# A change to a kernel

A Trainium2 kernel in raw Bass. Each change is traced through the code before it is run; then its result is given, and at the end why.

## The inputs

From the reference program:

~~~python
D_MODEL = 1024
BATCH = 1
SEQ = 2048
DEPTH = 1
CHUNK = 64
N_META = 16
PREFIX_LEN = 128
HEAD_DIM = 64
A_HEADS = 8
A_KV_HEADS = 2
A_GROUP = A_HEADS // A_KV_HEADS
WINDOW = 128
WINDOW_CHUNKS = WINDOW // CHUNK
B_HEADS = 8
Q_BLOCK = 128
D_MIX = (A_HEADS + B_HEADS) * HEAD_DIM
N_BUCKETS = 32
MAX_DISTANCE = 128
N_GROUPS = 4
EXPERTS_PER_GROUP = 8
N_EXPERTS = N_GROUPS * EXPERTS_PER_GROUP
TOP_K_IN_GROUP = 2
D_EXPERT = 512
MOE_BLOCK = 128
LN_EPS = 1e-5
DN_ALPHA = (2 * DEPTH) ** 0.25
DN_BETA = (8 * DEPTH) ** -0.25
N_IN = 2 * A_HEADS * 0 + A_HEADS * HEAD_DIM + 2 * A_KV_HEADS * HEAD_DIM + 3 * B_HEADS * HEAD_DIM + B_HEADS
kernel_name = "hybrid_swa_sink_fox_hmoe_block"
_drawn_inputs = setup_inputs
def setup_inputs(seed: int = 0) -> dict:
    key = jax.random.key(seed)
    ks = jax.random.split(key, 24)
    f32 = jnp.float32
    def nrm(k, shape, scale):
        return jax.random.normal(k, shape, f32) * scale
    return {
        'x': nrm(ks[0], (BATCH, SEQ, D_MODEL), 1.0),
        'meta': nrm(ks[1], (N_META, D_MODEL), 1.0),
        'ln_in_g': 1.0 + nrm(ks[2], (D_MODEL,), 0.02),
        'ln_in_b': nrm(ks[3], (D_MODEL,), 0.02),
        'rel_bias': nrm(ks[4], (N_BUCKETS, A_HEADS), 0.5),
        'w_in': nrm(ks[5], (DEPTH, D_MODEL, N_IN), D_MODEL ** -0.5),
        'b_f': jnp.linspace(1.0, 6.0, B_HEADS, dtype=f32)[None, :] + nrm(ks[6], (DEPTH, B_HEADS), 0.1),
        'sinks': nrm(ks[7], (DEPTH, A_HEADS), 0.5),
        'w_o': nrm(ks[8], (DEPTH, D_MIX, D_MODEL), D_MIX ** -0.5 * DN_BETA),
        'ln1_g': 1.0 + nrm(ks[9], (DEPTH, D_MODEL), 0.02),
        'ln1_b': nrm(ks[10], (DEPTH, D_MODEL), 0.02),
        'w_rg': nrm(ks[11], (DEPTH, D_MODEL, N_GROUPS), D_MODEL ** -0.5),
        'b_rg': nrm(ks[12], (DEPTH, N_GROUPS), 0.01),
        'w_re': nrm(ks[13], (DEPTH, D_MODEL, N_EXPERTS), D_MODEL ** -0.5),
        'b_re': nrm(ks[14], (DEPTH, N_EXPERTS), 0.01),
        'w_e_gate': nrm(ks[15], (DEPTH, N_EXPERTS, D_MODEL, D_EXPERT), D_MODEL ** -0.5),
        'w_e_up': nrm(ks[16], (DEPTH, N_EXPERTS, D_MODEL, D_EXPERT), D_MODEL ** -0.5),
        'w_e_down': nrm(ks[17], (DEPTH, N_EXPERTS, D_EXPERT, D_MODEL), D_EXPERT ** -0.5 * DN_BETA),
        'ln2_g': 1.0 + nrm(ks[18], (DEPTH, D_MODEL), 0.02),
        'ln2_b': nrm(ks[19], (DEPTH, D_MODEL), 0.02),
    }
def setup_inputs(seed=0):
    import zlib
    import numpy as np
    out = dict(_drawn_inputs(seed))
    spreads = {}
    factors = {'meta': 8.022,
     'sinks': 64.0,
     'b_rg': 7.108,
     'b_re': 19.711,
     'ln2_g': 8.469,
     'ln2_b': 8.271}
    for name, (base, spread) in spreads.items():
        noise = np.random.default_rng([zlib.crc32(name.encode()), seed]).standard_normal(out[name].shape)
        drawn = base * np.exp(spread * noise) if base else spread * noise
        out[name] = __import__('jax').numpy.asarray(drawn.astype(out[name].dtype))
    for name, factor in factors.items():
        out[name] = (out[name] * factor).astype(out[name].dtype)
    return out
~~~

## The kernel

This version passes the check below. Parts that the changes do not touch are left out, as marked.

~~~python
from contextlib import ExitStack
import concourse.bass as bass
from concourse import mybir
ALU = mybir.AluOpType
ACT = mybir.ActivationFunctionType
AX = mybir.AxisListType
F32 = mybir.dt.float32
F32R = mybir.dt.float32r
I32 = mybir.dt.int32
U32 = mybir.dt.uint32
P = 128
D = 1024
KT = D // P
SEQ = 2048
META = 16
TOK = SEQ + META
TILES = SEQ // P
HD = 64
A_HEADS = 8
A_KV = 2
# ... lines 21 to 29 left out
N_GROUPS = 4
PER_GROUP = 8
N_EXPERTS = N_GROUPS * PER_GROUP
D_EXPERT = 512
# ... lines 34 to 43 left out
def wait(engine, sem, value):
    if isinstance(value, int) and value <= 0:
        return
    engine.wait_ge(sem, value)
# ... lines 48 to 52 left out
    def sb(self, name, shape, dt=F32):
        return self.ctx.enter_context(self.nc.sbuf_tensor(f"{self.phase}_{name}", shape, dt))
    def ps(self, name, shape, dt=F32):
        return self.ctx.enter_context(self.nc.psum_tensor(f"{self.phase}_{name}", shape, dt))
    def sem(self, name):
        self.cleared.append(self.nc.alloc_semaphore(name=f"{self.phase}_{name}"))
        return self.cleared[-1]
# ... lines 60 to 65 left out
def row_broadcast(ap, parts):
    return bass.AP(ap.tensor, ap.offset, [[0, parts]] + [list(x) for x in ap.ap])
def phase_project(nc, sems, ident, t, gates):
    with ExitStack() as ctx:
        m = Space(nc, ctx, "proj", sems)
        gain = m.sb("gain", [P, D])
        shift = m.sb("shift", [P, D])
# ... lines 73 to 84 left out
        GW = GROUP_CHUNKS * P
        w_raw = m.sb("w_raw", [P, 2, KT, GW])
        w_hi = m.sb("w_hi", [P, 2, KT, GW], F32R)
        w_lo = m.sb("w_lo", [P, 2, KT, GW], F32R)
# ... lines 89 to 101 left out
        const_in = m.sem("const_in")
# ... lines 103 to 105 left out
        w_in = [m.sem(f"w_in{i}") for i in range(2)]
# ... lines 107 to 116 left out
        w_high = m.sem("w_high")
        w_split = m.sem("w_split")
# ... lines 119 to 167 left out
            def body(sb, first, last):
                for g in range(GROUPS):
                    if g + 1 < GROUPS:
                        load_w(sb, g + 1)
                    elif not last:
                        load_w(sb + 1, 0)
                    if g < 4 and not last:
                        load_x(tile_slot(sb + 1, g), x_rows(sb + 1, g), P)
# ... lines 176 to 227 left out
        def _(act):
# ... lines 229 to 236 left out
            def norm(tile, rows):
                n, slot, use = tile
                x, nm = xt[0:rows, slot], nmean[0:rows, slot:slot + 1]
                act.wait_ge(x_in[slot], 16 * (use + 1))
                wait(act, h_ready, n - 1)
                nc.scalar.activation(junk[0:rows], x, ACT.Copy, scale=-1.0 / D, accum_out=nm).then_inc(averaged, 1)
                act.wait_ge(averaged, n + 1)
                nc.scalar.activation(junk[0:rows], x, ACT.Square, bias=nm,
                                     accum_out=ssq[0:rows, slot:slot + 1]).then_inc(squared, 1)
                act.wait_ge(squared, n + 1)
                nc.scalar.activation(std[0:rows, slot:slot + 1], ssq[0:rows, slot:slot + 1], ACT.Sqrt,
                                     scale=1.0 / D, bias=eps[0:rows, :]).then_inc(rooted, 1)
# ... lines 249 to 303 left out
        def _(dve):
# ... lines 305 to 309 left out
            def norm(tile, rows):
                n, slot, use = tile
                dve.wait_ge(rooted, n + 1)
                nc.vector.reciprocal(rstd[0:rows, slot:slot + 1], std[0:rows, slot:slot + 1]).then_inc(scaled, 1)
                wait(dve, h_stored[slot], 16 * (use if slot else use - 1))
                wait(dve, transposed, n - 1)
                nc.vector.scalar_tensor_tensor(out=hrow[0:rows, slot], in0=xt[0:rows, slot],
                                               scalar=nmean[0:rows, slot:slot + 1], in1=gain[0:rows],
                                               op0=ALU.add, op1=ALU.mult).then_inc(normed, 1)
                dve.wait_ge(scaled, n + 1)
                dve.wait_ge(normed, n + 1)
                nc.vector.scalar_tensor_tensor(out=hrow[0:rows, slot], in0=hrow[0:rows, slot],
                                               scalar=rstd[0:rows, slot:slot + 1], in1=shift[0:rows],
                                               op0=ALU.mult, op1=ALU.add).then_inc(h_ready, 1)
# ... lines 324 to 368 left out
        def _(pe):
# ... lines 370 to 377 left out
            def products(out, whi, wlo, hhi, hlo):
                for k in range(KT):
                    nc.tensor.matmul(out, whi[:, k], hhi[:, k], start=k == 0, stop=False)
                    nc.tensor.matmul(out, whi[:, k], hlo[:, k], start=False, stop=False)
                    last = nc.tensor.matmul(out, wlo[:, k], hhi[:, k], start=False, stop=k == KT - 1)
                return last
# ... lines 384 to 387 left out
            def body(sb, first, last):
# ... lines 389 to 391 left out
                def turn_v(vi, c):
                    pe.wait_ge(chunk_out, CPS * sb + c + 1)
                    wait(pe, v_ready, 5 * sb + vi)
                    for j in range(4):
                        done = nc.tensor.transpose(ps_v[:, j * P:(j + 1) * P], vT[:, vi % 2, j * P:(j + 1) * P], ident[:])
                    done.then_inc(v_turned, 1)
                pe.wait_ge(hT_split, 1 + 4 * (sb + 1))
                for c in range(CPS):
# ... lines 400 to 408 left out
                    if first and (c in meta_chunks or c == CHUNKS):
                        i = meta_chunks.index(c) if c != CHUNKS else 10
                        done = products(ps_meta[:, i * META:(i + 1) * META], whi, wlo, mT_hi[:], mT_lo[:])
# ... lines 412 to 419 left out
                if first:
# ... lines 421 to 425 left out
                    for i in range(4):
                        done = nc.tensor.transpose(ps_v[0:META, i * P:(i + 1) * P],
# ... lines 428 to 447 left out
def phase_window(nc, sems, ident, t, gates):
    with ExitStack() as ctx:
        m = Space(nc, ctx, "win", sems)
        PREV = META + CHUNK
        SPAN = PREV + P
# ... lines 453 to 513 left out
        summed = m.sem("summed")
# ... lines 515 to 528 left out
        def is_tile(n, number):
            return isinstance(n, int) and n == number
        def before(n, slot, use):
            return n - 1, 1 - slot, use if slot else use - 1
        def after(n, slot, use):
            return n + 1, 1 - slot, use + 1 if slot else use
# ... lines 535 to 539 left out
        def _(sp):
# ... lines 541 to 554 left out
            def load(n, slot, use):
                if not is_tile(n, TILES - 1):
                    load_queries(*after(n, slot, use))
                wait(sp, pv_used, 2 * (n - 1))
                sp.dma_start(v_cur[:, slot], t["v"][bass.ds(META + n * P, P), 0:A_KV * HD]).then_inc(v_in[slot], 16)
                sp.dma_start(v_prev[0:META, slot], t["v"][0:META, 0:A_KV * HD]).then_inc(v_in[slot], 16)
                start = 0 if is_tile(n, 0) else n * P - CHUNK
                sp.dma_start(v_prev[META:PREV, slot],
                             t["v"][bass.ds(META + start, CHUNK), 0:A_KV * HD]).then_inc(v_in[slot], 16)
# ... lines 564 to 596 left out
        def _(act):
# ... lines 598 to 621 left out
            def copy_outputs(n, slot, use):
                for kv in range(A_KV):
                    act.wait_ge(pv_used, 2 * n + kv + 1)
                    wait(act, o_turned, 2 * n - 1 + kv)
                    nc.scalar.activation(oT[0:HD, kv], ps_o[kv][0:HD], ACT.Copy).then_inc(oT_out, 1)
# ... lines 627 to 649 left out
        def _(dve):
# ... lines 651 to 663 left out
            for kv in range(A_KV):
                dve.wait_ge(k_high, 2 * (kv + 1))
                for (src, dst), (_, high) in zip(windows(kv, k_lo), windows(kv, k_hi)):
                    nc.vector.tensor_tensor(dst, src, high.bitcast(F32), ALU.subtract).then_inc(k_split, 1)
            def queries_low(n, slot, use):
                dve.wait_ge(q_high, n + 1)
                nc.vector.tensor_tensor(q_two[HD:P, slot], q_raw[HD:P, slot], q_two[HD:P, slot].bitcast(F32),
                                        ALU.subtract).then_inc(q_split, 1)
            def add_bias(n, slot, use, half):
# ... lines 673 to 687 left out
                if half == 1:
                    wait(dve, sink_exp, n - 1)
                    nc.vector.tensor_tensor(gap[:, slot], sink[:], top[:, slot], ALU.subtract).then_inc(gapped, 1)
# ... lines 691 to 694 left out
            def sums(n, slot, use):
                dve.wait_ge(probs, A_HEADS * (n + 1))
                dve.wait_ge(sink_exp, n + 1)
                nc.vector.tensor_tensor(inv[:, slot], total[:, slot], esink[:, slot], ALU.add).then_inc(summed, 1)
                dve.wait_ge(summed, n + 1)
# ... lines 700 to 713 left out
            nc.vector.tensor_tensor(forget[:], fa[:], fm[:], ALU.subtract).then_inc(dstep, 1)
# ... lines 715 to 739 left out
        def _(pe):
# ... lines 741 to 744 left out
            def scores(n, slot, use):
                pe.wait_ge(q_split, n + 1)
                for h in range(A_HEADS):
# ... lines 748 to 752 left out
                    done = nc.tensor.matmul(out, q_two[:, slot, h], window_of(k_lo, kv, n), start=False, stop=True)
                    if h % 2:
                        done.then_inc(s_done, 1)
            def turn(n, slot, use, i):
# ... lines 757 to 760 left out
                for j, h in enumerate(heads):
                    out = ps_pT[:, i % 2, j * P:(j + 1) * P]
                    if i % 2 == 0:
                        done = nc.tensor.transpose(out[0:PREV], s[:, slot, h, 0:PREV], ident[:])
                    else:
                        done = nc.tensor.transpose(out, s[:, slot, h, PREV:SPAN], ident[:])
                done.then_inc(p_turned, 1)
            def values(n, slot, use, kv):
# ... lines 769 to 773 left out
                cols = slice(kv * HD, (kv + 1) * HD)
                nc.tensor.matmul(ps_o[kv][0:HD], v_prev[0:PREV, slot, cols], pT[0:PREV, 2 * kv], start=True, stop=False)
                nc.tensor.matmul(ps_o[kv][0:HD], v_cur[:, slot, cols], pT[:, 2 * kv + 1], start=False, stop=True
                                 ).then_inc(pv_used, 1)
            def turn_back(n, slot, use):
                for kv in range(A_KV):
                    pe.wait_ge(oT_out, 2 * n + kv + 1)
                    for j in range(4):
                        done = nc.tensor.transpose(ps_o[kv][:, j * P:(j + 1) * P], oT[:, kv, j * P:(j + 1) * P], ident[:])
                    done.then_inc(o_turned, 1)
# ... lines 784 to 790 left out
            def body(n, slot, use):
                scores(n, slot, use)
                if not is_tile(n, 0):
                    if not is_tile(n, 1):
                        turn_back(*before(*before(n, slot, use)))
                    attend(*before(n, slot, use))
                if is_tile(n, TILES - 1):
                    turn_back(*before(n, slot, use))
                    attend(n, slot, use)
                    turn_back(n, slot, use)
# ... lines 801 to 817 left out
def phase_forget(nc, sems, ident, t):
    with ExitStack() as ctx:
# ... lines 820 to 824 left out
        S_BANKS, T_BANKS = 3, 3
        P_SLOTS = 4
# ... lines 827 to 883 left out
        summed = m.sem("summed")
# ... lines 885 to 912 left out
        def _(sp):
            def body(pair, last):
                for u in range(2):
                    head = 2 * pair + u
                    row = u * HD + pair * P
                    cols = bass.ds(A_KV * HD + row, HD)
# ... lines 919 to 927 left out
                    if isinstance(pair, int) and head == 0:
                        sp.wait_ge(v_tail, 1)
                    sp.dma_start(v_raw[:, 0:TILES], t["v"][0:SEQ, cols].rearrange("(b p) d -> p b d", p=P)
                                 ).then_inc(v_in, 16)
                    sp.dma_start(v_raw[0:META, TILES], t["v"][SEQ:TOK, cols]).then_inc(v_in, 16)
                    wait(sp, biased, CHS * (pair - 1) + CHS // 2 * (u + 1) + 1)
                    sp.dma_start(ncum[:, u], row_broadcast(t["ncum"][bass.ds(head, 1), :].squeeze(0), P)
# ... lines 935 to 937 left out
        def _(pool):
# ... lines 939 to 943 left out
            def split_low(pair, u):
                head = 2 * pair + u
                pool.wait_ge(k_high, head + 1)
                nc.gpsimd.tensor_tensor(k_lo[:, u], k_raw[:], k_hi[:, u].bitcast(F32), ALU.subtract).then_inc(k_split, 1)
                pool.wait_ge(k_split, head + 1)
                pool.wait_ge(q_high, head + 1)
                nc.gpsimd.tensor_tensor(q_two[HD:P, u], q_raw[HD:P], q_two[HD:P, u].bitcast(F32),
                                        ALU.subtract).then_inc(q_split, 1)
                pool.wait_ge(q_split, head + 1)
                pool.wait_ge(v_high, head + 1)
                nc.gpsimd.tensor_tensor(v_lo[:, u], v_raw[:], v_hi[:, u].bitcast(F32), ALU.subtract).then_inc(v_split, 1)
# ... lines 955 to 958 left out
            def body(pair, last):
                split_low(pair, 1)
                store(pair, 0)
                if not last:
                    split_low(pair + 1, 0)
                store(pair, 1)
# ... lines 965 to 969 left out
        def _(act):
            def split_high(pair, u):
# ... lines 972 to 974 left out
                nc.scalar.activation(k_hi[:, u], k_raw[:], ACT.Copy).then_inc(k_high, 1)
                act.wait_ge(q_in, 32 * (head + 1))
                nc.scalar.activation(q_two[:, u], q_raw[:], ACT.Copy).then_inc(q_high, 1)
                act.wait_ge(v_in, 32 * (head + 1))
                wait(act, pv_group, GRS * (pair - 1) + GRS // 2 * (u + 1))
                nc.scalar.activation(v_hi[:, u], v_raw[:], ACT.Copy).then_inc(v_high, 1)
            def exponentials(pair, n, piece, first, width):
                slot = n % SLOTS
                if piece == 0:
                    act.wait_ge(maxed, TILES2 * pair + n + 1)
                    wait(act, summed, TILES2 * pair + n + 1 - 2 * SLOTS)
                done = nc.scalar.activation(s[:, slot, first:first + width], s[:, slot, first:first + width], ACT.Exp,
                                            bias=ntop[:, slot:slot + 1], accum_out=total[:, n % (2 * SLOTS), piece:piece + 1])
                done.then_inc(probs, 1)
            def probabilities_high(pair, number, blocks):
                act.wait_ge(p_turned, GRS * pair + number + 1)
                wait(act, pv_group, GRS * pair + number + 1 - P_SLOTS)
                cols = slice(0, len(blocks) * P)
                nc.scalar.activation(pT_hi[:, number % P_SLOTS, cols], ps_pT[number % T_BANKS][:, cols],
                                     ACT.Copy).then_inc(pT_high, 1)
            def copy_output(pair, number):
# ... lines 996 to 1000 left out
                nc.scalar.activation(oT[0:HD, n % 2], ps_o[n % 2][0:HD, 0:P], ACT.Copy).then_inc(oT_out, 1)
# ... lines 1002 to 1018 left out
            nc.scalar.activation(future_r[:], future[:], ACT.Copy).then_inc(masks_ready, 1)
            nc.scalar.activation(ident_r[:], ident[:], ACT.Copy).then_inc(masks_ready, 1)
# ... lines 1021 to 1023 left out
        def _(dve):
# ... lines 1025 to 1045 left out
            def probabilities_low(pair, number, blocks):
                dve.wait_ge(pT_high, GRS * pair + number + 1)
                slot, cols = number % P_SLOTS, slice(0, len(blocks) * P)
                nc.vector.tensor_tensor(pT_lo[:, slot, cols], ps_pT[number % T_BANKS][:, cols],
                                        pT_hi[:, slot, cols].bitcast(F32),
                                        ALU.subtract).then_inc(pT_split, 1)
            def outputs_of(pair, number):
# ... lines 1053 to 1058 left out
                nc.vector.tensor_reduce(inv[:, slot:slot + 1], total[:, n % (2 * SLOTS), 0:len(pieces(n))],
                                        AX.X, ALU.add).then_inc(summed, 1)
                dve.wait_ge(summed, TILES2 * pair + n + 1)
# ... lines 1062 to 1068 left out
            def body(pair, last):
                for _, work in steps():
                    for what, n, (number, *rest) in work:
                        if what == "scores":
                            add_bias(pair, n, number, *rest)
                        else:
                            probabilities_low(pair, number, *rest)
                            outputs_of(pair, number - BACK)
                for number in range(GRS, GRS + BACK):
                    outputs_of(pair, number - BACK)
# ... lines 1079 to 1083 left out
        def _(pe):
            def scores(pair, n, number, key, width):
# ... lines 1086 to 1095 left out
                done = nc.tensor.matmul(bank[:, 0:width], q, k_lo[:, u, key:key + width], start=False,
                                        stop=masked >= key + width)
                if masked < key + width:
                    done = nc.tensor.matmul(bank[:, masked - key:width], ident_r[:],
                                            future_r[:, masked - P * i:key + width - P * i], start=False, stop=True)
                done.then_inc(s_done, 1)
            def turn(pair, n, number, blocks):
# ... lines 1103 to 1105 left out
                for j, (_, key, width) in enumerate(blocks):
                    done = nc.tensor.transpose(ps_pT[number % T_BANKS][0:width, j * P:(j + 1) * P],
                                               s[:, n % SLOTS, key:key + width], ident[:])
                done.then_inc(p_turned, 1)
            def values(pair, number):
# ... lines 1111 to 1119 left out
                for j, (b, _, width) in enumerate(blocks):
# ... lines 1121 to 1125 left out
                    done = nc.tensor.matmul(out, v_lo[0:width, u, b], high, start=False, stop=b == i + 1)
                done.then_inc(pv_group, 1)
# ... lines 1128 to 1133 left out
            def body(pair, last):
                for _, work in steps():
                    for what, n, item in work:
                        if what == "scores":
                            scores(pair, n, *item)
                        else:
                            turn(pair, n, *item)
                            turn_back(pair, item[0] - BACK)
                            values(pair, item[0] - PRODUCTS)
                for number in range(GRS, GRS + BACK):
                    turn_back(pair, number - BACK)
                    values(pair, number - PRODUCTS)
            pe.wait_ge(zeroed, T_BANKS + 1)
            pe.wait_ge(masks_ready, 2)
            head_pairs(pe, body)
def phase_mix(nc, sems, ident, t, logits):
    with ExitStack() as ctx:
        m = Space(nc, ctx, "mix", sems)
# ... lines 1152 to 1158 stand in the diff
        b_router = m.sb("b_router", [P, NR])
        eps = m.sb("eps", [P, 1])
        o = m.sb("o", [P, 2, D])
        h = m.sb("h", [P, 2, D])
        oT_hi = m.sb("oT_hi", [P, 2, KT, P], F32R)
        oT_lo = m.sb("oT_lo", [P, 2, KT, P], F32R)
        r = m.sb("r", [P, 2, D])
        h1 = m.sb("h1", [P, 2, D])
        junk = m.sb("junk", [P, D])
        h1T = m.sb("h1T", [P, KT, P])
        nmean = m.sb("nmean", [P, 2])
        ssq = m.sb("ssq", [P, 2])
        std = m.sb("std", [P, 2])
        rstd = m.sb("rstd", [P, 2])
        ps_oT = m.ps("ps_oT", [P, KT, P])
# ... lines 1174 to 1182 stand in the diff
        h_in = [m.sem(f"h_in{i}") for i in range(2)]
        o_turned = m.sem("o_turned")
        oT_high = m.sem("oT_high")
        oT_split = m.sem("oT_split")
        mixed = m.sem("mixed")
        summed = m.sem("summed")
        averaged = m.sem("averaged")
        squared = m.sem("squared")
# ... lines 1191 to 1197 left out
        routed = m.sem("routed")
        logits_ready = m.sem("logits_ready")
        block = ctx.enter_context(nc.Block())
        def tiles(engine, body):
            body(0, 0, 0)
            body(1, 1, 0)
            with engine.Fori(1, TILES // 2 - 1) as pair:
                body(2 * pair, 0, pair)
# ... lines 1206 to 1233 stand in the diff
            nc.gpsimd.memset(eps[:], EPS).then_inc(eps_ready, 1)
            def store(n, slot, use):
                pool.wait_ge(h1_ready, n + 1)
                pool.dma_start(t["h1"][bass.ds(n * P, P), :], h1[:, slot]).then_inc(h1_stored[slot], 16)
            tiles(pool, store)
            for i in range(2):
# ... lines 1240 to 1248 stand in the diff
                nc.scalar.activation(oT_hi[:, slot], ps_oT[:], ACT.Copy).then_inc(oT_high, 1)
            def norm(n, slot, use):
                nm = nmean[:, slot:slot + 1]
                act.wait_ge(summed, n + 1)
                wait(act, h1_ready, n - 1)
                nc.scalar.activation(junk[:], r[:, slot], ACT.Copy, scale=-1.0 / D, accum_out=nm).then_inc(averaged, 1)
                act.wait_ge(averaged, n + 1)
                nc.scalar.activation(junk[:], r[:, slot], ACT.Square, bias=nm,
                                     accum_out=ssq[:, slot:slot + 1]).then_inc(squared, 1)
                act.wait_ge(squared, n + 1)
                nc.scalar.activation(std[:, slot:slot + 1], ssq[:, slot:slot + 1], ACT.Sqrt,
                                     scale=1.0 / D, bias=eps[:]).then_inc(rooted, 1)
            def copy_h1T(n, slot, use):
                act.wait_ge(h1_turned, n + 1)
                wait(act, routed, n)
# ... lines 1264 to 1283 stand in the diff
            def residual(n, slot, use):
                dve.wait_ge(h_in[slot], 16 * (use + 1))
                dve.wait_ge(mixed, n + 1)
                nc.vector.scalar_tensor_tensor(out=r[:, slot], in0=h[:, slot], scalar=ALPHA, in1=ps_mix[:],
                                               op0=ALU.mult, op1=ALU.add).then_inc(summed, 1)
            def norm(n, slot, use):
                dve.wait_ge(rooted, n + 1)
                nc.vector.reciprocal(rstd[:, slot:slot + 1], std[:, slot:slot + 1]).then_inc(scaled, 1)
                wait(dve, h1_stored[slot], 16 * use)
                wait(dve, h1_turned, n - 1)
                nc.vector.scalar_tensor_tensor(out=h1[:, slot], in0=r[:, slot], scalar=nmean[:, slot:slot + 1],
                                               in1=gain[:], op0=ALU.add, op1=ALU.mult).then_inc(normed, 1)
                dve.wait_ge(scaled, n + 1)
                dve.wait_ge(normed, n + 1)
                nc.vector.scalar_tensor_tensor(out=h1[:, slot], in0=h1[:, slot], scalar=rstd[:, slot:slot + 1],
                                               in1=shift[:], op0=ALU.mult, op1=ALU.add).then_inc(h1_ready, 1)
            def keep_logits(n, slot, use):
# ... lines 1301 to 1316 stand in the diff
        def _(pe):
            def turn_o(n, slot, use):
                pe.wait_ge(o_in[slot], 16 * (use + 1))
                wait(pe, oT_split, n)
# ... lines 1321 to 1357 stand in the diff
LEAST_PAIRS = 2 * SEQ // P // 2
def phase_route(nc, sems, ident, t, logits, route):
    with ExitStack() as ctx:
        m = Space(nc, ctx, "route", sems)
        T, G, E, X = TILES, N_GROUPS, PER_GROUP, N_EXPERTS
        left_g = m.sb("left_g", [P, G])
        left_x = m.sb("left_x", [P, X])
        before = m.sb("before", [P, P])
# ... lines 1366 to 1418 left out
        def _(pool):
# ... lines 1420 to 1435 left out
            constant(nc.gpsimd.affine_select(out=before[:], in_=ones[:], compare_op=ALU.is_gt, fill=0.0, base=0,
# ... lines 1437 to 1441 left out
            for i in range(2):
                pool.wait_ge(rows_ready, i + 1)
                for n in range(T):
                    pool.indirect_dma_start(out=t["row_token"], out_offset=bass.IndirectOffsetOnAxis(
                        ap=route["row"][i][:, n:n + 1], axis=0), in_=(token, second)[i][:, n:n + 1], in_offset=None
# ... lines 1447 to 1455 left out
        def _(dve):
# ... lines 1457 to 1473 left out
            v.tensor_tensor(gcand[:], gl, wide(gmax[:], G), ALU.subtract).then_inc(to_exp, 1)
# ... lines 1475 to 1477 left out
            then(v.tensor_scalar(hide[:], group[:], 1.0, -NEG, ALU.subtract, ALU.mult))
            for g in range(G):
                cols = slice(g * E, (g + 1) * E)
                v.tensor_tensor(el[:, :, cols], xl[:, :, cols], group[:, :, g:g + 1].to_broadcast([P, T, E]), ALU.mult)
            then(v.memset(first[:], 0.0))
            for g in range(G):
                cols = slice(g * E, (g + 1) * E)
                last = v.tensor_tensor(el[:, :, cols], el[:, :, cols], hide[:, :, g:g + 1].to_broadcast([P, T, E]), ALU.add)
# ... lines 1486 to 1496 left out
            v.tensor_tensor(den[:], top[1][:], top[0][:], ALU.subtract).then_inc(to_exp, 1)
# ... lines 1498 to 1500 left out
            then(v.tensor_tensor(route["gate"][0][:], den[:], gweight[:], ALU.mult))
            then(v.tensor_tensor(route["gate"][1][:], route["gate"][0][:], ratio[:], ALU.mult))
# ... lines 1503 to 1509 left out
            then(v.tensor_tensor(blocks[:], ends[:], blocks[:], ALU.subtract))
# ... lines 1511 to 1513 left out
            for i in range(2):
                then(v.tensor_tensor(cand[:], place[:], pick[i][:], ALU.mult))
                then(v.tensor_reduce(row_f[:], cand[:], AX.X, ALU.add))
                v.tensor_copy(route["row"][i][:], row_f[:]).then_inc(rows_ready, 1)
# ... lines 1518 to 1521 left out
            v.tensor_copy(route["expert"][:, 0:ROWS], expert_f[:])
            v.memset(route["expert"][:, ROWS:], 0)
            v.memset(route["fresh"][:, ROWS:], 0)
            v.memset(route["tokens"][:, ROWS:], float(NOBODY))
            v.memset(route["codes"][:, ROWS:], float(NOBODY))
            v.memset(route["fresh"][:, 0:1], 1)
            then(v.tensor_tensor(route["fresh"][:, 1:ROWS], expert_f[:, 1:ROWS], expert_f[:, 0:ROWS - 1], ALU.not_equal))
            then(v.tensor_scalar(pairs_i[:], ends[0:1, X - 1:X], float(1 - 2 * LEAST_PAIRS), None, ALU.add))
            then(v.tensor_scalar(route["more_pairs"][:], pairs_i[:], 1, None, ALU.arith_shift_right))
            dve.wait_ge(tok_turned, 1)
            codes = route["codes"][:, 0:ROWS]
            then(v.tensor_copy(codes, ps_tok[:, 0:ROWS]))
            then(v.tensor_scalar(route["tokens"][:, 0:ROWS], codes, float(SEQ), float(-SEQ), ALU.is_ge, ALU.mult))
            then(v.tensor_tensor(route["tokens"][:, 0:ROWS], route["tokens"][:, 0:ROWS], codes, ALU.add))
        @block.tensor
        def _(pe):
# ... lines 1538 to 1540 left out
            nc.tensor.matmul(ps_rank[:].rearrange("p t x -> p (t x)"), before[:], flat, start=True, stop=True)
# ... lines 1542 to 1545 left out
def phase_experts(nc, sems, ident, t, route):
    with ExitStack() as ctx:
        m = Space(nc, ctx, "moe", sems)
        DT = D_EXPERT // P
        RING = 4
        w_raw = m.sb("w_raw", [P, KT, 2, D_EXPERT])
        d_raw = m.sb("d_raw", [P, DT, D])
        w_hi = m.sb("w_hi", [P, RING, 2 * D_EXPERT], F32R)
        w_lo = m.sb("w_lo", [P, RING, 2 * D_EXPERT], F32R)
# ... lines 1555 to 1612 left out
        def block_pairs(engine, body):
            more = engine.value_load(route["more_pairs"][0:1, 0:1], min_val=0, max_val=ROWS // 2 - LEAST_PAIRS)
# ... lines 1615 to 1623 left out
        def is_block(b, number):
            return isinstance(b, int) and b == number
        def before(b, slot, use):
            return b - 1, 1 - slot, use if slot else use - 1
        def after(b, slot, use):
            return b + 1, 1 - slot, use + 1 if slot else use
        @block.sync
        def _(sp):
            def look_up(b):
                return (sp.value_load(route["expert"][0:1, bass.ds(b, 1)], min_val=0, max_val=N_EXPERTS - 1),
                        sp.value_load(route["fresh"][0:1, bass.ds(b, 1)], min_val=0, max_val=1))
            def fetch_gate_up(b):
                expert, fresh = look_up(b)
                for half in range(2):
                    ks = slice(half * KT // 2, (half + 1) * KT // 2)
                    wait(sp, *gu_count(b - 1, KT // 2 * (half + 1) - 1))
                    wait(sp, *gu_count(b - 1, GU_POOL[half]))
                    for j, name in enumerate(("w_e_gate", "w_e_up")):
                        src = t[name][0, bass.ds(expert, 1)].squeeze(0).rearrange("(k p) n -> p k n", p=P)
                        sp.dma_start(w_raw[:, ks, j], src[:, ks], cond=fresh).then_inc(gu_in[half], 16)
            def fetch_down(b):
# ... lines 1645 to 1647 left out
                for half in range(2):
                    ks = slice(half * DT // 2, (half + 1) * DT // 2)
# ... lines 1650 to 1652 left out
            def body(b, slot, use):
                fetch_gate_up(b + 1)
                fetch_down(b)
            block_pairs(sp, body)
        @block.gpsimd
        def _(pool):
# ... lines 1659 to 1672 left out
            def gu_low(b, k):
                pool.wait_ge(gu_high, KT * b + k + 1)
                nc.gpsimd.tensor_tensor(w_lo[:, k % RING], w_raw[:, k].rearrange("p j n -> p (j n)"),
                                        w_hi[:, k % RING].bitcast(F32), ALU.subtract).then_inc(gu_split_pool, GU_STEP)
            def dn_low(b, k):
                pool.wait_ge(dn_high, DT * b + k + 1)
                nc.gpsimd.tensor_tensor(d_lo[:, k], d_raw[:, k], d_hi[:, k].bitcast(F32),
                                        ALU.subtract).then_inc(dn_split_pool, DN_STEP)
# ... lines 1681 to 1687 left out
            def body(b, slot, use):
# ... lines 1689 to 1691 left out
                if not is_block(b, 0):
                    gather(*after(b, slot, use))
# ... lines 1694 to 1713 left out
        def _(act):
            def gu_highs(b, ks):
                for k in ks:
# ... lines 1717 to 1719 left out
                    nc.scalar.activation(w_hi[:, k % RING], w_raw[:, k].rearrange("p j n -> p (j n)"),
                                         ACT.Copy).then_inc(gu_high, 1)
            def dn_highs(b):
                for k in range(DT):
# ... lines 1724 to 1726 left out
                    nc.scalar.activation(d_hi[:, k], d_raw[:, k], ACT.Copy).then_inc(dn_high, 1)
            def x_high(b, slot):
                act.wait_ge(x_turned, b + 1)
                wait(act, gu_used, KT * (b - 1))
                nc.scalar.activation(xT_hi[:, slot], ps_x[:], ACT.Copy).then_inc(xT_high, 1)
# ... lines 1732 to 1735 left out
            def hidden_high(b):
                act.wait_ge(h_turned, b + 1)
                wait(act, dn_used, DT * b)
                nc.scalar.activation(hT_hi[:], ps_h[:], ACT.Copy).then_inc(hT_high, 1)
            def output(b, slot, use):
                act.wait_ge(dn_used, DT * (b + 1))
                wait(act, y_stored[slot], 16 * use)
                nc.scalar.activation(y[:, slot], ps_y[:], ACT.Copy).then_inc(y_copied, 1)
            x_high(0, 0)
            def body(b, slot, use):
                gu_highs(b, range(0, KT // 2))
                if not is_block(b, 0):
                    if not is_block(b, 1):
                        output(b - 2, slot, use - 1)
                    hidden_high(b - 1)
                gu_highs(b, range(KT // 2, KT))
                if not is_block(b, 0):
                    dn_highs(b - 1)
                swish(b)
                x_high(b + 1, 1 - slot)
# ... lines 1756 to 1761 left out
        def _(dve):
# ... lines 1763 to 1770 left out
            def gu_lows(b, ks):
                for k in ks:
                    if k in GU_DVE:
                        dve.wait_ge(gu_high, KT * b + k + 1)
                        nc.vector.tensor_tensor(w_lo[:, k % RING], w_raw[:, k].rearrange("p j n -> p (j n)"),
                                                w_hi[:, k % RING].bitcast(F32), ALU.subtract).then_inc(gu_split_dve, 1)
            def dn_lows(b):
                for k in DN_DVE:
                    dve.wait_ge(dn_high, DT * b + k + 1)
                    nc.vector.tensor_tensor(d_lo[:, k], d_raw[:, k], d_hi[:, k].bitcast(F32),
                                            ALU.subtract).then_inc(dn_split_dve, 1)
            def x_low(b, slot):
                dve.wait_ge(xT_high, b + 1)
                nc.vector.tensor_tensor(xT_lo[:, slot], ps_x[:], xT_hi[:, slot].bitcast(F32), ALU.subtract).then_inc(xT_split, 1)
# ... lines 1785 to 1790 left out
            def hidden_low(b):
                dve.wait_ge(hT_high, b + 1)
                nc.vector.tensor_tensor(hT_lo[:], ps_h[:], hT_hi[:].bitcast(F32), ALU.subtract).then_inc(hT_split, 1)
            def body(b, slot, use):
                if not is_block(b, 0):
                    pick_index(*after(b, slot, use))
                gu_lows(b, range(0, KT // 2))
                if not is_block(b, 0):
                    hidden_low(b - 1)
                gu_lows(b, range(KT // 2, KT))
                if not is_block(b, 0):
                    dn_lows(b - 1)
                    pick_code(*before(b, slot, use))
                swish(b)
                x_low(b + 1, 1 - slot)
# ... lines 1806 to 1813 left out
        def _(pe):
            def gate_up(b, slot):
                pe.wait_ge(xT_split, b + 1)
                wait(pe, hidden, b)
                for k in range(KT):
                    wait(pe, *gu_count(b, k))
                    for j in range(2):
                        out, cols = ps_gu[:, j], slice(j * D_EXPERT, (j + 1) * D_EXPERT)
                        nc.tensor.matmul(out, xT_hi[:, slot, k], w_hi[:, k % RING, cols], start=k == 0, stop=False)
                        nc.tensor.matmul(out, xT_hi[:, slot, k], w_lo[:, k % RING, cols], start=False, stop=False)
                        done = nc.tensor.matmul(out, xT_lo[:, slot, k], w_hi[:, k % RING, cols],
                                                start=False, stop=k == KT - 1)
                    done.then_inc(gu_used, 1)
            def down(b):
                pe.wait_ge(hT_split, b + 1)
                wait(pe, y_copied, b)
                for k in range(DT):
                    wait(pe, *dn_count(b, k))
                    for j in range(D // 512):
                        out, cols = ps_y[:, j * 512:(j + 1) * 512], slice(j * 512, (j + 1) * 512)
                        nc.tensor.matmul(out, hT_hi[:, k], d_hi[:, k, cols], start=k == 0, stop=False)
                        nc.tensor.matmul(out, hT_hi[:, k], d_lo[:, k, cols], start=False, stop=False)
                        done = nc.tensor.matmul(out, hT_lo[:, k], d_hi[:, k, cols], start=False, stop=k == DT - 1)
                    done.then_inc(dn_used, 1)
            def turn_x(b, slot, use):
                pe.wait_ge(x_in[slot], 16 * (use + 1))
                wait(pe, xT_split, b)
                for k in range(KT):
                    done = nc.tensor.transpose(ps_x[:, k], x[:, slot, k * P:(k + 1) * P], ident[:])
                done.then_inc(x_turned, 1)
            def turn_hidden(b):
                pe.wait_ge(hidden, b + 1)
                wait(pe, hT_split, b)
                for k in range(DT):
                    done = nc.tensor.transpose(ps_h[:, k], hid[:, k * P:(k + 1) * P], ident[:])
                done.then_inc(h_turned, 1)
            turn_x(0, 0, 0)
            def body(b, slot, use):
                gate_up(b, slot)
                turn_x(*after(b, slot, use))
                if not is_block(b, 0):
                    down(b - 1)
                turn_hidden(b)
            pairs = block_pairs(pe, body)
            down(2 * pairs - 1)
def phase_combine(nc, sems, t, route):
    with ExitStack() as ctx:
        m = Space(nc, ctx, "out", sems)
        gain = m.sb("gain", [P, D])
        shift = m.sb("shift", [P, D])
# ... lines 1864 to 1874 left out
        const_in = m.sem("const_in")
# ... lines 1876 to 1897 left out
        def is_tile(n, number):
            return isinstance(n, int) and n == number
        def after(n, slot, use):
            return n + 1, 1 - slot, use + 1 if slot else use
        @block.sync
        def _(sp):
            sp.dma_start(gain[:], row_broadcast(t["ln2_g"][0], P)).then_inc(const_in, 16)
            sp.dma_start(shift[:], row_broadcast(t["ln2_b"][0], P)).then_inc(const_in, 16)
            def load(n, slot, use):
                wait(sp, based, n - 1)
                sp.dma_start(h1[:, slot], t["h1"][bass.ds(n * P, P), :]).then_inc(h1_in[slot], 16)
                wait(sp, added, n - 1)
                for i, y in enumerate((y0, y1)):
                    sp.dma_start(y[:, slot], t["y"][bass.ds(i * SEQ + n * P, P), :]).then_inc(y_in[slot], 16)
# ... lines 1912 to 1929 left out
            def body(n, slot, use):
                if not is_tile(n, TILES - 1):
                    scale_base(*after(n, slot, use))
                nm = nmean[:, slot:slot + 1]
                act.wait_ge(added, n + 1)
                wait(act, ready, n - 1)
                nc.scalar.activation(junk[:], base[:, slot], ACT.Copy, scale=-1.0 / D, accum_out=nm).then_inc(averaged, 1)
                act.wait_ge(averaged, n + 1)
                nc.scalar.activation(junk[:], base[:, slot], ACT.Square, bias=nm,
                                     accum_out=ssq[:, slot:slot + 1]).then_inc(squared, 1)
                act.wait_ge(squared, n + 1)
                nc.scalar.activation(std[:, slot:slot + 1], ssq[:, slot:slot + 1], ACT.Sqrt, scale=1.0 / D,
                                     bias=eps[:]).then_inc(rooted, 1)
# ... lines 1943 to 1956 left out
            def body(n, slot, use):
                if not is_tile(n, TILES - 1):
                    add_experts(*after(n, slot, use))
                dve.wait_ge(rooted, n + 1)
                nc.vector.reciprocal(rstd[:, slot:slot + 1], std[:, slot:slot + 1]).then_inc(scaled, 1)
                wait(dve, stored[slot], 16 * use)
                nc.vector.scalar_tensor_tensor(out=out[:, slot], in0=base[:, slot], scalar=nmean[:, slot:slot + 1],
                                               in1=gain[:], op0=ALU.add, op1=ALU.mult).then_inc(normed, 1)
                dve.wait_ge(scaled, n + 1)
                dve.wait_ge(normed, n + 1)
                nc.vector.scalar_tensor_tensor(out=out[:, slot], in0=out[:, slot], scalar=rstd[:, slot:slot + 1],
                                               in1=shift[:], op0=ALU.mult, op1=ALU.add).then_inc(ready, 1)
            tiles(dve, body)
def hybrid_block_kernel(nc, t):
    with ExitStack() as ctx:
# ... lines 1972 to 1976 left out
        ident = ctx.enter_context(nc.sbuf_tensor("ident", [P, P], F32))
# ... lines 1978 to 1986 left out
        route = {"row": [keep.sb(f"row{i}", [P, TILES], I32) for i in range(2)],
# ... lines 1988 to 2014 left out
~~~

## The check

Each version is built for the chip and then run in the instruction-level simulator with its race detector on. The run must end, and the outputs must be finite and agree with the reference within bounds. A version can fail by a data race, a semaphore race, a deadlock, NaN or inf, wrong values, a read of memory that it has not written, or a refusal by the build. The simulator fills memory that was never written with NaN and refuses most reads of bytes that still belong to an earlier tile.

## Change 1, to the kernel above

~~~diff
--- before.py
+++ after.py
@@ -1152,7 +1152,7 @@
         NR = N_GROUPS + N_EXPERTS
         gain = m.sb("gain", [P, D])
         shift = m.sb("shift", [P, D])
-        w_raw = m.sb("w_raw", [P, 2, D])
+        w_raw = m.sb("w_raw", [P, KT, D])
         w_hi = m.sb("w_hi", [P, KT, D], F32R)
         w_lo = m.sb("w_lo", [P, KT, D], F32R)
         w_router = m.sb("w_router", [P, KT, NR])
@@ -1174,9 +1174,10 @@
         ps_mix = m.ps("ps_mix", [P, D])
         ps_hT = m.ps("ps_hT", [P, KT, P])
         ps_router = m.ps("ps_router", [P, 512])
-        const_in = m.sem("const_in")
+        norm_in = m.sem("norm_in")
+        router_in = m.sem("router_in")
         eps_ready = m.sem("eps_ready")
-        w_in = [m.sem(f"w_in{i}") for i in range(2)]
+        w_in = [m.sem(f"w_in{k}") for k in range(KT)]
         w_high = m.sem("w_high")
         w_split = m.sem("w_split")
         o_in = [m.sem(f"o_in{i}") for i in range(2)]
@@ -1206,28 +1207,33 @@
                 body(2 * pair + 1, 1, pair)
             body(TILES - 2, 0, TILES // 2 - 1)
             body(TILES - 1, 1, TILES // 2 - 1)
-        def is_tile(n, number):
-            return isinstance(n, int) and n == number
+        def is_tile(n, *numbers):
+            return isinstance(n, int) and n in numbers
         def before(n, slot, use):
             return n - 1, 1 - slot, use if slot else use - 1
         def after(n, slot, use):
             return n + 1, 1 - slot, use + 1 if slot else use
         @block.sync
         def _(sp):
-            def load(n, slot, use):
+            def load_o(n, slot):
                 wait(sp, o_turned, n - 1)
                 sp.dma_start(o[:, slot], t["o"][bass.ds(n * P, P), :]).then_inc(o_in[slot], 16)
+            def load_h(n, slot):
                 wait(sp, summed, n - 1)
                 sp.dma_start(h[:, slot], t["h"][bass.ds(n * P, P), :]).then_inc(h_in[slot], 16)
-            sp.dma_start(gain[:], row_broadcast(t["ln1_g"][0], P)).then_inc(const_in, 16)
-            sp.dma_start(shift[:], row_broadcast(t["ln1_b"][0], P)).then_inc(const_in, 16)
-            sp.dma_start(w_router[:, :, 0:N_GROUPS], t["w_rg"][0].rearrange("(k p) n -> p k n", p=P)).then_inc(const_in, 16)
-            sp.dma_start(w_router[:, :, N_GROUPS:], t["w_re"][0].rearrange("(k p) n -> p k n", p=P)).then_inc(const_in, 16)
-            sp.dma_start(b_router[:, 0:N_GROUPS], row_broadcast(t["b_rg"][0], P)).then_inc(const_in, 16)
-            sp.dma_start(b_router[:, N_GROUPS:], row_broadcast(t["b_re"][0], P)).then_inc(const_in, 16)
+            def load(n, slot, use):
+                if not is_tile(n, 0):
+                    load_o(n, slot)
+                load_h(n, slot)
+            load_o(0, 0)
             for k in range(KT):
-                wait(sp, w_split, k - 1)
-                sp.dma_start(w_raw[:, k % 2], t["w_o"][0, k * P:(k + 1) * P, :]).then_inc(w_in[k % 2], 16)
+                sp.dma_start(w_raw[:, k], t["w_o"][0, k * P:(k + 1) * P, :]).then_inc(w_in[k], 16)
+            sp.dma_start(gain[:], row_broadcast(t["ln1_g"][0], P)).then_inc(norm_in, 16)
+            sp.dma_start(shift[:], row_broadcast(t["ln1_b"][0], P)).then_inc(norm_in, 16)
+            sp.dma_start(w_router[:, :, 0:N_GROUPS], t["w_rg"][0].rearrange("(k p) n -> p k n", p=P)).then_inc(router_in, 16)
+            sp.dma_start(w_router[:, :, N_GROUPS:], t["w_re"][0].rearrange("(k p) n -> p k n", p=P)).then_inc(router_in, 16)
+            sp.dma_start(b_router[:, 0:N_GROUPS], row_broadcast(t["b_rg"][0], P)).then_inc(router_in, 16)
+            sp.dma_start(b_router[:, N_GROUPS:], row_broadcast(t["b_re"][0], P)).then_inc(router_in, 16)
             tiles(sp, load)
         @block.gpsimd
         def _(pool):
@@ -1240,9 +1246,6 @@
                 pool.wait_ge(h1_stored[i], 16 * TILES // 2)
         @block.scalar
         def _(act):
-            for k in range(KT):
-                act.wait_ge(w_in[k % 2], 16 * (k // 2 + 1))
-                nc.scalar.activation(w_hi[:, k], w_raw[:, k % 2], ACT.Copy).then_inc(w_high, 1)
             def turned_high(n, slot, use):
                 act.wait_ge(o_turned, n + 1)
                 wait(act, mixed, n - 1)
@@ -1264,20 +1267,20 @@
                 nc.scalar.activation(h1T[:], ps_hT[:], ACT.Copy).then_inc(h1T_ready, 1)
             act.wait_ge(eps_ready, 1)
             turned_high(0, 0, 0)
+            for k in range(KT):
+                act.wait_ge(w_in[k], 16)
+                nc.scalar.activation(w_hi[:, k], w_raw[:, k], ACT.Copy).then_inc(w_high, 1)
             def body(n, slot, use):
                 if not is_tile(n, TILES - 1):
                     turned_high(*after(n, slot, use))
+                norm(n, slot, use)
                 if not is_tile(n, 0):
                     copy_h1T(*before(n, slot, use))
-                norm(n, slot, use)
                 if is_tile(n, TILES - 1):
                     copy_h1T(n, slot, use)
             tiles(act, body)
         @block.vector
         def _(dve):
-            for k in range(KT):
-                dve.wait_ge(w_high, k + 1)
-                nc.vector.tensor_tensor(w_lo[:, k], w_raw[:, k % 2], w_hi[:, k].bitcast(F32), ALU.subtract).then_inc(w_split, 1)
             def turned_low(n, slot, use):
                 dve.wait_ge(oT_high, n + 1)
                 nc.vector.tensor_tensor(oT_lo[:, slot], ps_oT[:], oT_hi[:, slot].bitcast(F32), ALU.subtract).then_inc(oT_split, 1)
@@ -1301,16 +1304,21 @@
                 dve.wait_ge(routed, n + 1)
                 nc.vector.tensor_tensor(logits[:, bass.ds(n, 1), :].squeeze(1), ps_router[:, 0:NR], b_router[:],
                                         ALU.add).then_inc(logits_ready, 1)
-            dve.wait_ge(const_in, 96)
             turned_low(0, 0, 0)
+            for k in range(KT):
+                dve.wait_ge(w_high, k + 1)
+                nc.vector.tensor_tensor(w_lo[:, k], w_raw[:, k], w_hi[:, k].bitcast(F32), ALU.subtract).then_inc(w_split, 1)
+            dve.wait_ge(norm_in, 32)
+            dve.wait_ge(router_in, 64)
             def body(n, slot, use):
                 if not is_tile(n, TILES - 1):
                     turned_low(*after(n, slot, use))
+                if not is_tile(n, 0, 1):
+                    keep_logits(*before(*before(n, slot, use)))
                 residual(n, slot, use)
-                if not is_tile(n, 0):
-                    keep_logits(*before(n, slot, use))
                 norm(n, slot, use)
                 if is_tile(n, TILES - 1):
+                    keep_logits(*before(n, slot, use))
                     keep_logits(n, slot, use)
             tiles(dve, body)
         @block.tensor
@@ -1321,37 +1329,56 @@
                 for k in range(KT):
                     done = nc.tensor.transpose(ps_oT[:, k], o[:, slot, k * P:(k + 1) * P], ident[:])
                 done.then_inc(o_turned, 1)
-            def mix(n, slot, use):
-                pe.wait_ge(oT_split, n + 1)
-                wait(pe, summed, n)
-                for c in range(D // 512):
-                    out, cols = ps_mix[:, c * 512:(c + 1) * 512], slice(c * 512, (c + 1) * 512)
-                    for k in range(KT):
-                        nc.tensor.matmul(out, oT_hi[:, slot, k], w_hi[:, k, cols], start=k == 0, stop=False)
-                        nc.tensor.matmul(out, oT_hi[:, slot, k], w_lo[:, k, cols], start=False, stop=False)
-                        done = nc.tensor.matmul(out, oT_lo[:, slot, k], w_hi[:, k, cols], start=False, stop=k == KT - 1)
+            def products(slot, c, k):
+                out, cols = ps_mix[:, c * 512:(c + 1) * 512], slice(c * 512, (c + 1) * 512)
+                nc.tensor.matmul(out, oT_hi[:, slot, k], w_hi[:, k, cols], start=k == 0, stop=False)
+                nc.tensor.matmul(out, oT_hi[:, slot, k], w_lo[:, k, cols], start=False, stop=False)
+                return nc.tensor.matmul(out, oT_lo[:, slot, k], w_hi[:, k, cols], start=False, stop=k == KT - 1)
+            def mix(n, slot, c):
+                if c == 0:
+                    pe.wait_ge(oT_split, n + 1)
+                    wait(pe, summed, n)
+                for k in range(KT):
+                    done = products(slot, c, k)
+                if c == D // 512 - 1:
+                    done.then_inc(mixed, 1)
+            def mix_first(slot):
+                pe.wait_ge(oT_split, 1)
+                for k in range(KT):
+                    pe.wait_ge(w_split, k + 1)
+                    for c in range(D // 512):
+                        done = products(slot, c, k)
                 done.then_inc(mixed, 1)
-            def route(n, slot, use):
+            def turn_h1(n, slot, use):
                 pe.wait_ge(h1_ready, n + 1)
                 wait(pe, h1T_ready, n)
                 for k in range(KT):
                     done = nc.tensor.transpose(ps_hT[:, k], h1[:, slot, k * P:(k + 1) * P], ident[:])
                 done.then_inc(h1_turned, 1)
+            def router(n):
                 pe.wait_ge(h1T_ready, n + 1)
                 wait(pe, logits_ready, n)
                 for k in range(KT):
                     done = nc.tensor.matmul(ps_router[:, 0:NR], h1T[:, k], w_router[:, k], start=k == 0, stop=k == KT - 1)
                 done.then_inc(routed, 1)
+            def body(n, slot, use):
+                if not is_tile(n, 0, TILES - 1):
+                    turn_o(*after(n, slot, use))
+                if is_tile(n, 0):
+                    mix_first(slot)
+                    turn_o(*after(n, slot, use))
+                else:
+                    mix(n, slot, 0)
+                    if not is_tile(n, 1):
+                        router(n - 2)
+                    mix(n, slot, 1)
+                    turn_h1(*before(n, slot, use))
+                if is_tile(n, TILES - 1):
+                    router(n - 1)
+                    turn_h1(n, slot, use)
+                    router(n)
             turn_o(0, 0, 0)
-            pe.wait_ge(w_split, KT)
-            def body(n, slot, use):
-                if not is_tile(n, TILES - 1):
-                    turn_o(*after(n, slot, use))
-                mix(n, slot, use)
-                if not is_tile(n, 0):
-                    route(*before(n, slot, use))
-                if is_tile(n, TILES - 1):
-                    route(n, slot, use)
+            pe.wait_ge(router_in, 64)
             tiles(pe, body)
 ROWS = 64
 NOBODY = 4 * SEQ
~~~

### Trace

1. The diff, hunk by hunk.
- `w_raw` goes from `[P, 2, D]` to `[P, KT, D]`.
- `const_in` splits into `norm_in` and `router_in`; `w_in` goes from 2 to 8 semaphores.
- `is_tile` takes several numbers. SP's `load` splits into `load_o`/`load_h`, with `load_o(0, 0)` issued first; weight DMAs have no wait; constants follow the weights.
- ACT: the weight loop moves after `turned_high(0, 0, 0)`; `norm(n)` now precedes `copy_h1T(n-1)`.
- DVE: the weight loop moves after `turned_low(0, 0, 0)`; two constant waits replace one; `keep_logits` lags by two tiles and precedes `residual`.
- PE: `mix` splits by half of ps_mix; `mix_first` runs k outermost; `route` splits into `turn_h1` and `router`, the latter placed between the halves.

2. Space. w_raw is now 8·1024·4 = 32 KiB, w_hi and w_lo 32 KiB each: 96. gain and shift add 8; o, h, oT_hi, oT_lo, r and h1 add 48; junk and h1T add 8; router and bias are about 1.3 KiB. The phase needs about 161.5 KiB, plus ident (0.5), logits (16·36·4, about 2.3) and small route tiles. This is far below the roughly 208 KiB the Trainium skill gives as usable. PSUM is unchanged: 2+2+2+1 = 7 banks. Semaphores rise by 7; whether phases share the 256 rests on left-out lines of `Space`.

3. Weights. `sp.dma_start(w_raw[:, k], ...).then_inc(w_in[k], 16)` writes each slot once, so dropping `wait(sp, w_split, k - 1)` removes a wait whose reuse is gone. ACT waits `w_in[k]` at 16, writes `w_hi[:, k]`, raises w_high; DVE waits `w_high >= k + 1` and reads both. PE waits `w_split >= k + 1`, which follows w_high, before reading w_hi and w_lo at k. Each w_in has one DMA, so 16 means the full landing.

4. Constants. norm_in collects 2·16 = 32, router_in 4·16 = 64. DVE waits both before any `gain`, `shift` or `b_router` read; PE waits `router_in` 64 before any `w_router` read. Both waits ask the full total, so partial completions of different DMAs cannot meet them.

5. SP loads. load_o(0) runs once up front and `load(0)` skips it. Tile 2 waits o_turned >= 1 and summed >= 1 before refilling slot 0; turn_o(0) waited `o_in[0] >= 16` before that o_turned, so no later increment overlaps the wait. Tile 15 waits 14 on each, covering tile 13 of slot 1.

6. Start-up as a possible deadlock. PE turn_o(0) gives o_turned 1; ACT turned_high(0) gives oT_high 1, then w_high 1..8; DVE turned_low(0) gives oT_split 1, then w_split 1..8. SP issues every weight and constant with no wait. PE's router_in wait therefore ends, and mix_first follows w_split to 8 and gives mixed 1. turn_o(1) comes after it: oT_split >= 1 holds, o_turned 2. ACT body 0 and DVE body 0 need exactly o_turned 2, oT_high 2 and mixed 1. No cycle.

7. Does the k-outer order in mix_first spoil accumulation? c = 0 and c = 1 each fill 512 fp32, a separate 2 KiB bank, and each has start at its own k = 0. The Trainium skill limits the clearing of written bits to the output's bank, so the open groups do not clear each other.

8. Tile 1. PE: turn_o(2) (oT_split 2), mix(1,0) waiting oT_split 2 and summed 1, mix(1,1), mixed 2, turn_h1(0) waiting h1_ready 1. ACT: turned_high(2) waits o_turned 3 and mixed 1, so slot 0 of oT_hi is free; norm(1) waits summed 2; copy_h1T(0) waits h1_turned 1. DVE skips keep_logits, as `is_tile(n, 0, 1)` is true. All are met in turn.

9. Middle tile n = 6 (slot 0, symbolic). PE: turn_o(7) needs oT_split 7, from DVE body 5. mix(6,0) needs summed 6. router(4) needs h1T_ready 5 and logits_ready 4. h1T_ready 5 comes from ACT body 5's copy_h1T(4), after norm(5) (summed 6) and with h1_turned 5 from PE body 5 and routed 4 from router(3) in PE body 5. logits_ready 4 is DVE body 5's keep_logits(3). Then DVE body 6's keep_logits(4) meets routed 5, residual(6) meets mixed 7, ACT norm(6) meets summed 7. Nothing waits on a later step of the same body.

10. First loop trip, n = 2: router(0) has the symbolic waits h1T_ready >= 1 and logits_ready >= 0; the second is trivially true. `before(*before(2, 0, 1))` is (0, 0, 0), so the logits column is 0. No column is skipped: bodies 2..15 keep 0..13.

11. Last tile. PE: mix(15,0), router(13), mix(15,1), turn_h1(14), router(14), turn_h1(15), router(15). router(14) needs h1T_ready 15, from ACT copy_h1T(14) after norm(15), whose summed 16 needs mixed 16, already given; logits_ready 14 is keep_logits(13). turn_h1(15) needs h1_ready 16 from DVE norm(15), which waits h1_turned 14. Then keep_logits(14) meets routed 15, copy_h1T(15) meets h1_turned 16 and routed 15, and router(15) meets h1T_ready 16 and logits_ready 15. keep_logits(15) ends it.

12. Shared memory under the new order. ps_router: router(n) waits logits_ready n, after the previous read. h1T: copy_h1T(n) waits routed n, after router(n-1). ps_hT: turn_h1(n) waits h1T_ready n. ps_mix: the summed wait at c = 0 covers both halves, and `mixed` fires on the last product of c = 1; the Trainium skill says matmuls complete in program order, so the c = 0 half is finished too. oT_lo slot reuse follows turned_high's mixed wait through oT_high. ps_oT: DVE reads after oT_high and PE rewrites after oT_split, so no bank collision.

13. ACT reorder. norm's junk writes are ordered by the averaged and squared waits; copy_h1T touches only ps_hT and h1T. nmean, std and h1 slot reuse still rests on `wait(act, h1_ready, n - 1)`, and r slot reuse on DVE's earlier rooted and normed waits.

14. Weighing. No fault was met. The riskiest new access is router(n-2) inside the split mix, reading h1T and overwriting ps_router two tiles late; `wait(pe, logits_ready, n)` and `wait(act, routed, n)` close it. What remains is the unseen semaphore budget. The forecast is a pass.

Verdict before the run: it passes the check (chance of passing: 91 in 100).

### Result

The version passed the check. It also gave the right result on a Trainium2 chip.

## Why change 1 passed

A near version failed with a semaphore race:

~~~text
SemaphoreRace: Activation (I-15344) waits for semaphore $104 mix_w_in >= 16, which can be met by SP (I-15238) (incremented it to 16) and also by SP (I-15245) (incremented it to 128): on hardware the wait may pass after either.
~~~

From that version to this one:

~~~diff
--- before.py
+++ after.py
@@ -1178,5 +1178,5 @@
         router_in = m.sem("router_in")
         eps_ready = m.sem("eps_ready")
-        w_in = m.sem("w_in")
+        w_in = [m.sem(f"w_in{k}") for k in range(KT)]
         w_high = m.sem("w_high")
         w_split = m.sem("w_split")
@@ -1228,5 +1228,5 @@
             load_o(0, 0)
             for k in range(KT):
-                sp.dma_start(w_raw[:, k], t["w_o"][0, k * P:(k + 1) * P, :]).then_inc(w_in, 16)
+                sp.dma_start(w_raw[:, k], t["w_o"][0, k * P:(k + 1) * P, :]).then_inc(w_in[k], 16)
             sp.dma_start(gain[:], row_broadcast(t["ln1_g"][0], P)).then_inc(norm_in, 16)
             sp.dma_start(shift[:], row_broadcast(t["ln1_b"][0], P)).then_inc(norm_in, 16)
@@ -1269,5 +1269,5 @@
             turned_high(0, 0, 0)
             for k in range(KT):
-                act.wait_ge(w_in, 16 * (k + 1))
+                act.wait_ge(w_in[k], 16)
                 nc.scalar.activation(w_hi[:, k], w_raw[:, k], ACT.Copy).then_inc(w_high, 1)
             def body(n, slot, use):
~~~

The easiest place to break is the weight load. `w_raw` now has `KT` slots, so the loop `for k in range(KT)` issues eight DMAs with no `wait(sp, w_split, k - 1)` between them. All eight may be in flight together.

The line that keeps this right is `w_in = [m.sem(f"w_in{k}") for k in range(KT)]`. DMA k raises only `w_in[k]`, and ACT waits `act.wait_ge(w_in[k], 16)` before reading `w_raw[:, k]`. A count of 16 can then only mean that slot's full landing.

The near version had one `w_in` and waited `16 * (k + 1)`. Its message names a wait for `mix_w_in >= 16` that I-15238 (to 16) or I-15245 (to 128) could meet. These are likely the first and eighth weight DMAs, since 128 is 8 times 16. The Trainium skill's DMA page gives the rule: two DMAs in flight on one semaphore can fill each other's count, so each in-flight slot needs its own.

In the earlier kernel the two-entry `w_in` was protected by the removed `w_split` wait. DMA k was issued only after DVE had finished slot k - 2, hence after ACT's wait for it.

`norm_in` and `router_in` each collect several DMAs, but their waits ask for the full totals, 32 and 64.

The trace in hindsight. The forecast was right. Step 3 decided it: "Each w_in has one DMA, so 16 means the full landing" is the property the near version lacked. Step 4 applied the matching full-total argument to the constants.

Two steps hold false words. Step 6 says body 0 needs "exactly o_turned 2, oT_high 2 and mixed 1"; DVE also waits `h_in[0]` at 16 and `rooted` at 1, both supplied. Step 13 rests h1 slot reuse on `wait(act, h1_ready, n - 1)`; it rests on `wait(dve, h1_stored[slot], 16 * use)` and `wait(dve, h1_turned, n - 1)`. Neither alters the outcome.

Step 2 left the semaphore budget to unseen lines of `Space`; the build and run settle that it fits.

To carry over. When a change gives each weight DMA its own slot and drops the wait that spaced the loads, check that every DMA now in flight together has its own semaphore, or that every wait on a shared one asks for the full total.
